# A change to a kernel

A Trainium2 kernel in raw Bass. Each change is traced through the code before it is run; then its result is given, and at the end why.

## The inputs

From the reference program:

~~~python
D_MODEL = 1024
BATCH = 1
SEQ = 512
DEPTH = 1
CHUNK = 64
Q_BLOCK = 128
HEAD_DIM = 64
N_DIFF_HEADS = 4
N_SB_HEADS = 8
DIFF_WIDTH = N_DIFF_HEADS * 2 * HEAD_DIM
SB_WIDTH = N_SB_HEADS * HEAD_DIM
MIX_WIDTH = DIFF_WIDTH + SB_WIDTH
IN_WIDTH = 3 * MIX_WIDTH
D_FF = 4 * D_MODEL
ROPE_THETA = 10000.0
NORM_EPS = 1e-6
N_MOD = 6
DEPTH_2 = 2
N_MIXERS = 2
EXPAND = 2
D_INNER = EXPAND * D_MODEL
CONV_WIDTH = 31
CONV_IN_PROJ = 3 * D_INNER
RET_HEADS = 4
RET_QK_DIM = D_MODEL // RET_HEADS
RET_V_DIM = D_INNER // RET_HEADS
RET_IN_PROJ = 2 * RET_HEADS * RET_QK_DIM + 2 * D_INNER
CHUNK_2 = 128
ROPE_BASE = 10000.0
EPS = 1e-6
N_CONV_LAYERS = (DEPTH_2 + 1) // 2
N_RET_LAYERS = DEPTH_2 // 2
_first_inputs = second_inputs
_narrow_inputs = second_inputs
M_HEADS = 8
M_DQK = 64
M_DV = 128
M_QK = M_HEADS * M_DQK
M_V = M_HEADS * M_DV
M_CONV = 4
S_HEADDIM = 64
S_INNER = D_MODEL
S_HEADS = S_INNER // S_HEADDIM
S_GROUPS = 4
S_STATE = 128
S_CONV = 4
D_FF_3 = 2752
FFN_CONV = 3
def setup_inputs(seed=0):
    out = dict(first_inputs(seed))
    for name, value in second_inputs(seed + 1).items():
        if name != "x":
            out[name + "_2"] = value
    for name, value in third_inputs(seed + 2).items():
        if name != "x":
            out[name + "_3"] = value
    return out
def setup_inputs(seed=0):
    import zlib
    import numpy as np
    out = dict(_drawn_inputs(seed))
    spreads = {}
    factors = {'mix_norm_g': 3.235, 'lambda_q1': 5.858, 'lambda_k2': 8.0, 'diff_subln_g': 4.43}
    for name, (base, spread) in spreads.items():
        noise = np.random.default_rng([zlib.crc32(name.encode()), seed]).standard_normal(out[name].shape)
        drawn = base * np.exp(spread * noise) if base else spread * noise
        out[name] = __import__('jax').numpy.asarray(drawn.astype(out[name].dtype))
    for name, factor in factors.items():
        out[name] = (out[name] * factor).astype(out[name].dtype)
    return out
~~~

## The kernel

This version passes the check below. Parts that the changes do not touch are left out, as marked.

~~~python
import math
from contextlib import ExitStack, contextmanager
import concourse.bass as bass
import numpy as np
from concourse import mybir
F32 = mybir.dt.float32
F32R = mybir.dt.float32r
I32 = mybir.dt.int32
ALU = mybir.AluOpType
ACT = mybir.ActivationFunctionType
AX_X = mybir.AxisListType.X
ds = bass.ds
P = 128
S = 512
# ... lines 15 to 17 left out
TW = 256
# ... lines 19 to 32 left out
def constants():
# ... lines 34 to 43 left out
    sq = {
# ... lines 45 to 54 left out
    squares = np.concatenate([sq[n] for n in CONST_SQ], 1)
    inv = (1.0 / (f(10000.0) ** (np.arange(0, 64, 2, dtype=f) / f(64)))).astype(f)
    ang = np.arange(S, dtype=f)[None, :] * np.tile(inv, 4)[:, None]
    rope = np.stack([np.cos(ang.astype(np.float64)), np.sin(ang.astype(np.float64))], 1).astype(f)
# ... lines 59 to 67 left out
    return {"squares": squares, "rope": rope, "decay": decay, "inv_freq": inv_freq,
# ... lines 69 to 81 left out
def col(st, name, c, rows=P):
# ... lines 83 to 138 left out
        before = meeting(nc, f"{name}{n}")
        for engine in ("sync", "gpsimd"):
# ... lines 141 to 144 left out
def stage(nc, *parts):
    assert not {s.num for s in FINISHED} & {s.num for s in CURRENT}
    with nc.allow_non_contiguous_dma(reason="a few columns of parameters"), nc.Block() as block:
# ... lines 148 to 161 left out
def load_parts(nc, st, t):
    ctx = ExitStack()
    (cleared, const_in, rows_in, x_in, turned, params_out, xt_turned, x_out,
     lam_done, c_in, c_act, squares_in, first_rows_in) = sems(
        nc, ctx, "ld", "cleared const_in rows_in x_in turned params_out xt_turned x_out lam_done c_in c_act "
# ... lines 167 to 170 left out
    moves, r, st.col0 = [], 0, {}
# ... lines 172 to 174 left out
        st.col0[name] = r
# ... lines 176 to 208 left out
    other_moves = [(dst, src) for n, dst, src in moves if n > 0]
    AT_ONCE, BEHIND_NORM = 14, 30
    tail_rows = n_rows - 5 * P
    part, behind_norm, beside_weights, columns, lam_part = (Part(c) for c in (ctx, *(ExitStack() for _ in range(4))))
    part.c_act = c_act
    part.first_turned = turned, 1
    @part.sync
    def _(sp):
        sp.dma_start(xt, t["x"][0].rearrange("(b p) n -> p b n", p=P)).then_inc(x_in, 16)
    @part.scalar
    def _(act):
        act.dma_start(st.small[:, 8:8 + KC], t["c"][0].rearrange("(k p) -> p k", p=P)).then_inc(c_in, 16)
        act.dma_start(st.squares[:, :, :].rearrange("p s n -> p (s n)"), t["squares"]).then_inc(squares_in, 16)
        act.wait_ge(cleared, 1)
        for dst, src in first_moves:
            act.dma_start(dst, src).then_inc(first_rows_in, 16)
        for dst, src in other_moves[:AT_ONCE]:
            act.dma_start(dst, src).then_inc(rows_in, 16)
        silu_c = st.small[:, 8:8 + KC]
        act.wait_ge(c_in, 16)
        act.activation(silu_c, silu_c, ACT.Silu).then_inc(c_act, 1)
        for c in range(KC):
            act.wait_ge(xt_turned, c + 1)
            act.activation(st.X[:, c, :], st.PS[:, c % 4, :], ACT.Copy).then_inc(x_out, 1)
    @behind_norm.scalar
    def _(act):
        for dst, src in other_moves[AT_ONCE:AT_ONCE + BEHIND_NORM]:
            act.dma_start(dst, src).then_inc(rows_in, 16)
    @beside_weights.sync
    def _(sp):
        sp.wait_ge(cleared, 1)
        for dst, src in other_moves[AT_ONCE + BEHIND_NORM:]:
            sp.dma_start(dst, src).then_inc(rows_in, 16)
        for n, name in enumerate(("lambda_q1", "lambda_k1", "lambda_q2", "lambda_k2")):
            sp.dma_start(lam[:, n, :], t[name].to_broadcast([P, 64])).then_inc(const_in, 16)
        sp.dma_start(st.inv_freq[:, :], t["inv_freq"]).then_inc(const_in, 16)
        for n, (name, h) in enumerate((("m_i_bias_3", M_HEADS), ("m_f_bias_3", M_HEADS),
                                       ("s_dt_bias_3", S_HEADS), ("s_a_log_3", S_HEADS))):
            sp.dma_start(st.heads[0:h, n:n + 1], t[name].rearrange("a h -> h a")).then_inc(const_in, 16)
        for half in range(2):
            sp.dma_start(st.skip[64 * half:64 * half + 64, :],
                         t["s_d_3"].rearrange("a (c h) -> a h c", h=2)[:, half, :]
                         .to_broadcast([64, 8])).then_inc(const_in, 16)
    @lam_part.scalar
    def _(act):
        act.wait_ge(lam_done, 1)
        act.activation(st.small[:, 2:4], st.small[:, 0:2], ACT.Exp).then_inc(lam_done, 1)
    @part.gpsimd
    def _(pool):
        pool.memset(rows.rearrange("p s n -> p (s n)"), 0.0).then_inc(cleared, 1)
    @part.tensor
    def _(pe):
        pe.wait_ge(squares_in, 16)
        pe.wait_ge(x_in, 16)
        for c in range(KC):
            if c >= 4:
                pe.wait_ge(x_out, c - 3)
            for b in range(NB):
                mm = pe.transpose(st.PS[:, c % 4, b * P:(b + 1) * P], xt[:, b, c * P:(c + 1) * P], st.ident)
            mm.then_inc(xt_turned, 1)
        pe.wait_ge(first_rows_in, 16 * len(first_moves))
        pe.transpose(st.PS[:, 7, 0:P], rows[:, 0, :], st.ident).then_inc(turned, 1)
    @part.vector
    def _(dve):
        for e, c in st.eps.items():
            ins = dve.memset(c, e)
        ins.then_inc(params_out, 1)
    @columns.tensor
    def _(pe):
        pe.wait_ge(rows_in, 16 * len(other_moves))
        for s in range(1, 8):
            mm = pe.transpose(st.PS[:, 4 + (s - 1) // 4, (s - 1) % 4 * P:(s - 1) % 4 * P + used[s]],
                              rows[0:used[s], s, :], st.ident[0:used[s], 0:used[s]])
        mm.then_inc(turned, 1)
    @columns.scalar
    def _(act):
        act.wait_ge(turned, 2)
        act.activation(st.params[:, P:5 * P], st.PS[:, 4, :], ACT.Copy)
        act.activation(st.params[:, 5 * P:n_rows], st.PS[:, 5, 0:tail_rows], ACT.Copy).then_inc(params_out, 1)
    @lam_part.vector
# ... lines 289 to 295 stand in the diff
        dve.drain()
        dve.tensor_reduce(st.small[:, 0:1], lam[:, 4, :], AX_X, ALU.add)
        dve.tensor_reduce(st.small[:, 1:2], lam[:, 5, :], AX_X, ALU.add).then_inc(lam_done, 1)
        dve.wait_ge(lam_done, 2)
        dve.tensor_tensor(st.small[:, 4:5], st.small[:, 3:4], st.small[:, 2:3], ALU.subtract)
        dve.drain()
        dve.tensor_scalar(st.neg_lam, st.small[:, 4:5], -LAMBDA_INIT, None, ALU.add)
        dve.tensor_scalar(st.subln, col(st, "diff_subln_g", 0), 1.0 - LAMBDA_INIT, None, ALU.mult)
    part.eps_in = params_out, 1
    return part, behind_norm, beside_weights, columns, lam_part
def modulation_parts(nc, st, t, c_act, first_turned, norm_sum):
    ctx = ExitStack()
    SLOT = lambda s: st.raw_slot(s) if s < 2 else LATER_SLOT(s - 2)
    LATER_SLOT = lambda s: st.spare[:, 4 * s:4 * s + 4, :].rearrange("p c (h n) -> p (c h) n", h=2)
    N, BY_PE = 4, 3
    landed = sems(nc, ctx, "ada", " ".join(f"landed{s}" for s in range(N)))
    free = sems(nc, ctx, "ada", " ".join(f"free{s}" for s in range(N)))
    asked, added, by_pe, later_added, later_summed = sems(
        nc, ctx, "ada", "asked added by_pe later_added later_summed")
    first = 2 * D // TW
    later = 6 * D // TW - first
    rounds, by_dve = first // N, [n for n in range(first) if n != BY_PE]
    silu_c = st.small[:, 8:8 + KC]
    sums = st.A[:, 24:24 + len(by_dve), :].rearrange("p c (h n) -> p (c h) n", h=2)
    later_sums = st.A[:, 24:32, :].rearrange("p c (h n) -> p (c h) n", h=2)
    odd_sum = st.extra[:, 0, 0:TW]
    w = t["ada_w"][0].rearrange("(k p) n -> p k n", p=P)
    part, rest, later_v = (Part(c) for c in (ctx, ExitStack(), ExitStack()))
    assert later % N == 0
    def load(sp, slot, s, turn, c0):
        sp.wait_ge(free[s], turn + 1)
        sp.sem_inc(asked, 1)
        sp.dma_start(slot, w[:, :, ds(c0, TW)]).then_inc(landed[s], 16)
    @part.sync
    def _(sp):
        for n in range(first):
            load(sp, SLOT(n % N), n % N, n // N, n * TW)
        sp.wait_ge(free[0], rounds + 1)
    def second_slot_free(sp):
        sp.wait_ge(free[1], rounds + 1)
    def load_later(sp, n):
        if n < 2:
            sp.wait_ge(free[2 + n], rounds + 1)
        load(sp, LATER_SLOT(n % N), n % N, n // N + rounds, (first + n) * TW)
    @part.gpsimd
    def _(pool):
        for s in range(N):
            pool.nop().then_inc(free[s], 1)
    @part.tensor
    def _(pe):
        column = lambda n, b: st.PS[:, 6, 2 * n + b:2 * n + b + 1]
        def add_up(k):
            pe.wait_ge(added, k + 1)
            for b in range(2):
                for odd in range(2):
                    mm = pe.matmul(column(by_dve[k], b), sums[:, 2 * k + odd, b * P:(b + 1) * P],
                                   st.ones[:, 0:1], start=(odd == 0), stop=(odd == 1))
            return mm
        pe.wait_ge(c_act, 1)
        add_up(0)
        for c in range(KC // 2):
            norm_sum(pe, c)
        pe.wait_ge(landed[BY_PE], 16)
        for b in range(2):
            for k in range(KC):
                mm = pe.matmul(column(BY_PE, b), SLOT(BY_PE)[:, k, b * P:(b + 1) * P], silu_c[:, k:k + 1],
                               start=(k == 0), stop=(k == KC - 1))
        mm.then_inc(free[BY_PE], 1)
        for c in range(KC // 2, KC):
            norm_sum(pe, c)
        for k in range(1, len(by_dve)):
            mm = add_up(k)
        mm.then_inc(by_pe, 1)
    def accumulate(dve, tile, even, odd):
        for k in range(KC):
            a = odd if k % 2 else even
            if k < 2:
                dve.tensor_scalar(a, tile[:, k, :], silu_c[:, k:k + 1], None, ALU.mult)
            else:
                dve.scalar_tensor_tensor(a, tile[:, k, :], silu_c[:, k:k + 1], a, ALU.mult, ALU.add)
# ... lines 376 to 431 left out
def norm_part(nc, st, name, src, width, eps, gain, shift=None, out=None, split=None, centre=False,
# ... lines 433 to 441 left out
    NSQ = 4
    TOTAL, SUMSQ = (st.PS[:, k, :] for k in banks)
    sq = scratch[:, 0:NSQ, :]
# ... lines 445 to 450 left out
    def _(pe):
# ... lines 452 to 458 left out
        for c in range(n):
            pe.wait_ge(squared, c + 1)
            pe.matmul(SUMSQ, st.ones, sq[:, c % NSQ, :], start=(c == 0), stop=(c == n - 1)).then_inc(added, 1)
    @part.scalar
    def _(act):
        act.drain()
        for c in range(n):
# ... lines 466 to 471 left out
            act.activation(sq[:, c % NSQ, :], src[c], ACT.Square).then_inc(squared, 1)
        act.wait_ge(added, n)
        act.activation(sq[:, 0, :], SUMSQ, ACT.Ln, bias=st.eps_col(eps), scale=1.0 / width)
        act.drain()
        act.activation(rstd, sq[:, 0, :], ACT.Exp, scale=-0.5).then_inc(rstd_in, 1)
# ... lines 477 to 559 left out
class EarlyNorm:
    def __init__(self, nc, st, name, src_seg, eps, gain, split, shift=None, inner=None, scratch=19):
        self.nc, self.st, self.src, self.eps, self.gain, self.split = nc, st, src_seg, eps, gain, split
# ... lines 563 to 576 left out
        self.sq = [[A[:, scratch + 2 + 2 * k + j, :] for j in range(2)] for k in range(n)]
# ... lines 578 to 582 left out
        src_seg.after = self.after_tile
# ... lines 584 to 588 left out
    def halves_of_squares(self, c):
        if c == 0:
            return self.acc
        if c >= 6:
            return [q[c - 6] for q in self.sq]
        return [self.st.PS[:, 4 + c % 2, :]] if not self.inner else [self.st.PS[:, 4 + k, :] for k in range(2)]
    def scalar(self, act):
        st, X = self.st, self.st.X
# ... lines 597 to 652 left out
    def vector(self, dve):
        st, X = self.st, self.st.X
# ... lines 655 to 657 left out
        if self.inner:
            e = self.inner[1]
            dve.wait_ge(self.total, self.last_total)
            dve.tensor_scalar(self.sq[1][0], self.sums[1], e, None, ALU.add)
            dve.tensor_scalar(self.acc[1], self.sums[1], e, None, ALU.add).then_inc(self.mixed, 1)
            dve.drain()
            dve.scalar_tensor_tensor(self.acc[0], self.sq[1][0], self.eps, self.sums[0],
# ... lines 665 to 688 left out
    def tensor_sums(self, pe):
        pe.wait_ge(self.added, 5)
        pe.wait_ge(self.squared, 8)
        for out, a, q in zip(self.sums, self.acc, self.sq):
# ... lines 693 to 696 left out
        st = self.st
# ... lines 698 to 712 left out
class CentredNorm:
    def __init__(self, nc, st, name, src_seg, eps, gain, bias, split, pre=None):
        self.st, self.src, self.gain, self.bias, self.split, self.pre = st, src_seg, gain, bias, split, pre
# ... lines 716 to 724 left out
        self.sq = [spare(3 + k) for k in range(4)]
        self.own = [spare(7), spare(9), spare(8), spare(9), spare(8), spare(9), spare(10), spare(11)]
        self.TOTAL, self.SUMSQ = st.PS[:, 4, :], st.PS[:, 5, :]
        src_seg.after = self.after_tile
# ... lines 729 to 745 left out
    def tensor(self, pe):
# ... lines 747 to 756 left out
        for c in range(KC):
            pe.wait_ge(self.squared, c + 1)
            pe.matmul(self.SUMSQ, ones, self.sq[c % 4], start=(c == 0 and not self.pre),
                      stop=(c == KC - 1)).then_inc(self.summed, 1)
    def scalar(self, act):
        st, X = self.st, self.st.X
# ... lines 763 to 770 left out
        for c in range(KC):
# ... lines 772 to 774 left out
            act.activation(self.sq[c % 4], X[:, c, :], ACT.Square).then_inc(self.squared, 1)
        act.wait_ge(self.summed, KC)
        act.activation(self.sq[0], self.SUMSQ, ACT.Ln, bias=st.eps_col(self.eps), scale=1.0 / D)
        act.drain()
        act.activation(self.rstd, self.sq[0], ACT.Exp, scale=-0.5).then_inc(self.rstd_in, 1)
# ... lines 780 to 804 left out
def vector_halves(st, dve, columns):
    dve.tensor_copy(st.vec[:, :, 0], columns)
    dve.drain()
    dve.tensor_tensor(st.vec[:, :, 1], columns, st.vec[:, :, 0].bitcast(F32), ALU.subtract)
# ... lines 809 to 832 left out
class Seg:
# ... lines 834 to 841 left out
    def posted_at(self, i, p):
        at = [q for q, ph in enumerate(self.phases) if ph.dve]
        return i * len(at) + (self.post0 + at.index(p) + 1)
    def staged_at(self, i, p):
        at = [q for q, ph in enumerate(self.phases) if ph.stages]
        return i * len(at) + (self.stage0 + at.index(p) + 1)
    def made_at(self, i, p):
        at = [q for q, ph in enumerate(self.phases) if ph.halves]
        return i * len(at) + (self.made0 + at.index(p) + 1)
# ... lines 851 to 912 left out
        before = sum((g.base + q) % 2 == slot for q in range(p))
# ... lines 914 to 1029 left out
                            out = acc[:, b // 2, (b % 2) * TW:(b % 2) * TW + TW]
                            lhs, rhs = x[0:rows, k, b * P:(b + 1) * P], w[0:rows, k, 0:TW]
                        else:
                            out = acc[0:m, b, :]
                            lhs, rhs = w[0:rows, k, b * P:b * P + m], x[0:rows, k, :]
                            if early:
                                rhs = (early.RH if x is hi else early.RL)[k]
                        mm = pe.matmul(out, lhs, rhs, start=(k == parts[0][0] and n == 0),
                                       stop=(k == parts[-1][0] and n == 2))
                mm.then_inc(multiplied, 1)
        run(steps, "tensor", pe, seg)
    @part.scalar
    def _(act):
        for s in range(SLOTS):
            act.nop().then_inc(freed[s], 1)
        def round_stage(g, ph, i, p):
            act.wait_ge(made, g.made_at(i, p))
            act.activation(ph.halves[0][:, ds(i * 4 + 2 * p, 2), :], st.stage[:, p, :, :],
                           ACT.Copy).then_inc(rounded, 1)
        def seg(g):
            if not any(ph.act or ph.halves for ph in g.phases):
                return
            for t, turn, slot, i, p in seg_tiles(act, g):
                ph = g.phases[p]
                if not ph.act:
                    if ph.halves:
                        round_stage(g, ph, i, p)
                    if ph.act_more:
                        ph.act_more(act, i, p)
                    continue
                if ph.order == "dve+act":
                    act.wait_ge(posted, g.posted_at(i, p))
                else:
                    act.wait_ge(multiplied, t + SLOTS + 1)
                acc = acc_of(slot)
                if g.early is not None and isinstance(t, int) and t == g.base:
                    act.wait_ge(g.early.made, g.early.first_made)
                    acc = g.early.first
                ins = ph.act(act, acc, i, p)
                ins.then_inc(staged if ph.stages else freed[slot], 1)
                if ph.order == "gate":
                    act.drain().then_inc(freed[slot], 1)
                if ph.halves:
                    round_stage(g, ph, i, p)
                if ph.act_more:
                    ph.act_more(act, i, p)
        run(steps, "scalar", act, seg)
    return part
def to_chunks(st, c0, func=ACT.Copy, scale=1.0, step=4):
    def act(e, acc, i, p):
        return e.activation(st.A[:, ds(i * step + (c0 + 2 * p), 2), :], acc, func, scale=scale)
    return act
def to_tokens(view):
    def act(e, acc, i, p):
        return e.activation(view[:, :, ds(i * (2 * TW) + p * TW, TW)],
                            acc.rearrange("p b (h n) -> p (b h) n", h=2), ACT.Copy)
    return act
def staged_copy(st, func):
    def act(e, acc, i, p):
        return e.activation(st.stage[:, p, :, :], acc, func)
    return act
def on_stage(st, prod):
    def dve(e, acc, i, p):
        return prod(e, st.stage[:, p, :, :], acc, i, p)
    return dve
def add_to_x(st, gate=None, x_scale=1.0):
    def dve(e, acc, i, p):
        for b in range(2):
            x = st.X[:, ds(i * 4 + (2 * p + b), 1), :]
            a = acc[:, b:b + 1, :]
            if gate is not None:
                ins = e.scalar_tensor_tensor(x, a, gate[:, ds(i * 4 + (2 * p + b), 1)], x, ALU.mult, ALU.add)
            else:
                ins = e.scalar_tensor_tensor(x, x, x_scale, a, ALU.mult, ALU.add)
        return ins
    return dve
def chunks(t, a, n):
    return [t[:, a + c, :] for c in range(n)]
def rope_parts(nc, st, t, tables_free, groups=((0, 4, 1), (5, 2, 6), (3, 7))):
    ctx = ExitStack()
# ... lines 1110 to 1116 stand in the diff
    def _(sp):
        sp.wait_ge(*tables_free)
        sp.dma_start(st.spare[:, 0:2, :], t["rope"]).then_inc(tables_in, 16)
    def group(chunks_of):
        part = Part(ExitStack())
# ... lines 1122 to 1129 stand in the diff
            dve.wait_ge(tables_in, 16)
            for c in chunks_of:
                dve.wait_ge(rotated, ORDER.index(c) + 1)
                dve.tensor_tensor(SINED(c), ROTATED(c), sin, ALU.mult).then_inc(by_sin, 1)
                dve.tensor_tensor(st.A[:, c, :], st.A[:, c, :], cos, ALU.mult)
            dve.drain()
            for c in chunks_of:
                dve.tensor_tensor(st.A[:, c, :], st.A[:, c, :], SINED(c), ALU.add).then_inc(done, 1)
            dve.drain()
        return part
    return tables, [group(g) for g in groups], lambda h: (done, max(ORDER.index(h), ORDER.index(4 + h)) + 1)
def attention_part(nc, st, rope_done, hi, lo):
    ctx = ExitStack()
    (scored, maxed, exped, weighted, turned, wt_copied, summed, squared, ss_in, rstd_in, head_out) = sems(
        nc, ctx, "diff", "scored maxed exped weighted turned wt_copied summed squared ss rstd head_out")
    z_in, logged, sp_in, joined, suffixed, a_in, pv_done, pair_out, opened, hi_in, lo_in = sems(
        nc, ctx, "stick", "z logged softplus joined suffixed a pv pair_out opened hi lo")
    later_of, first_of = (lambda h: 2 * h + 1), (lambda h: 2 * h + 2)
    DH, SH, scale = DIFF_W // P, 8, 64 ** -0.5
    last = DH * NB
    E = lambda n, m: st.A[:, 24 + 2 * (n % 2) + m, :]
    WT = lambda n: st.A[:, 28 + n % 2, :]
    SQ, LN, RSTD = st.A[:, 30, :], st.spare[:, 0, :], st.A[:, 31, :]
    cols = lambda n: st.cols[:, 16 * (n % 2):16 * (n % 2) + 16]
    TURNED, D_OUT, S_OUT = st.PS[:, 5, :], st.PS[:, 6, :], st.PS[:, 7, :]
    SCORES = lambda m: st.PS[:, 3 + m, :]
    AREA = 1280
    START = (0, 512, 1024, 896)
    flat = lambda a: a.rearrange("p c n -> p (c n)")[:, 0:AREA]
    Z, L, SP, AW = flat(st.PS[:, 0:3, :]), flat(st.spare[:, 1:4, :]), flat(st.spare[:, 4:7, :]), flat(st.spare[:, 7:10, :])
    JOINED = st.spare[:, 10, 0:2 * P]
    first, later = (lambda a: a[:, 0:S]), (lambda a: a[:, S:AREA])
    def area(a, b, i=None):
        i = b if i is None else i
        return a[:, START[b] + (i - b) * P:START[b] + (NB - b) * P]
    SPLIT = (4, 0, 5, 1, 6, 2, 7, 3)
    RESULT = [st.A[:, c if c < 4 else 8 + c, :] for c in range(KC)]
    part = Part(ctx)
    part.ready = lambda k: (lo_in, SPLIT.index(k) + 1)
    part.k_order = SPLIT
    part.first_head_done = head_out, 1
    @part.tensor
    def _(pe):
        def scores(n):
            h, qb = divmod(n, NB)
            if qb == 0:
                pe.wait_ge(*rope_done(h))
            if n >= 1:
                pe.wait_ge(exped, n)
            for m in range(2):
                mm = pe.matmul(SCORES(m)[:, 0:(qb + 1) * P], st.A[64 * m:64 * m + 64, h, qb * P:(qb + 1) * P],
                               st.A[64 * m:64 * m + 64, 4 + h, 0:(qb + 1) * P], start=True, stop=True)
            mm.then_inc(scored, 1)
        def turn(n):
            h, qb = divmod(n, NB)
            pe.wait_ge(weighted, n + 1)
            if n >= 1:
                pe.wait_ge(wt_copied, n)
            if qb == 1 and h:
                pe.wait_ge(rstd_in, h)
            for kb in range(qb + 1):
                mm = pe.transpose(TURNED[:, kb * P:(kb + 1) * P], E(n, 0)[:, kb * P:(kb + 1) * P], st.ident)
            mm.then_inc(turned, 1)
        def weigh(n):
            h, qb = divmod(n, NB)
            pe.wait_ge(wt_copied, n + 1)
            if qb == 0 and h:
                pe.wait_ge(squared, h)
            for kb in range(qb + 1):
                mm = pe.matmul(D_OUT[:, qb * P:(qb + 1) * P], st.A[:, 8 + kb, h * P:(h + 1) * P],
                               WT(n)[:, kb * P:(kb + 1) * P], start=(kb == 0), stop=(kb == qb))
            if qb == NB - 1:
                mm.then_inc(summed, 1)
        def square_sum(h):
            pe.wait_ge(squared, h + 1)
            pe.wait_ge(wt_copied, min(NB * h + NB + 1, last))
            pe.matmul(TURNED, st.ones, SQ, start=True, stop=True).then_inc(ss_in, 1)
        def logits(h, blocks):
            c, half = h // 2, slice(64 * (h % 2), 64 * (h % 2) + 64)
            for b in blocks:
# ... lines 1210 to 1223 left out
        def later_sums(h):
            pe.wait_ge(sp_in, later_of(h))
            for b in (1, 2, 3):
                for i in range(b, NB):
                    pe.matmul(area(Z, b, i), st.sq["neg_upper"] if i == b else st.sq["neg_ones"],
# ... lines 1229 to 1231 left out
        def first_sums(h):
            pe.wait_ge(sp_in, first_of(h))
            pe.matmul(area(Z, 0), st.sq["neg_upper"], area(SP, 0), start=False, stop=False, skip_group_check=True)
            pe.matmul(Z[:, P:2 * P], st.sq["neg_ones"], area(SP, 1)[:, 0:P],
                      start=False, stop=False, skip_group_check=True)
            if h < SH - 1:
                pe.wait_ge(joined, h + 1)
                pe.matmul(Z[:, 2 * P:S], st.sq["neg_ones"], JOINED, start=False, stop=False, skip_group_check=True)
            else:
                pe.matmul(Z[:, 2 * P:S], st.sq["neg_ones"], area(SP, 1, 2),
                          start=False, stop=False, skip_group_check=True)
                for i in (2, 3):
                    pe.matmul(area(Z, 0, i), st.sq["neg_ones"], area(SP, i),
# ... lines 1245 to 1367 left out
    def _(dve):
        def later_max(h):
# ... lines 1370 to 1375 left out
            dve.tensor_tensor(one, one, st.sq["strict"], ALU.mult)
            two = SP[:, START[3]:START[2] + P].rearrange("p (a n) -> p a n", n=P)
            dve.tensor_tensor(two, two, st.sq["strict"].unsqueeze(1).to_broadcast([P, 2, P]), ALU.mult)
            dve.drain().then_inc(sp_in, 1)
        def first_max(h):
# ... lines 1381 to 1386 left out
            dve.tensor_tensor(one, one, st.sq["strict"], ALU.mult)
            dve.drain().then_inc(sp_in, 1)
        def maxima(n):
            dve.wait_ge(scored, n + 1)
            w = (n % NB + 1) * P
            for m in range(2):
                dve.tensor_tensor(SCORES(m)[:, w - P:w], SCORES(m)[:, w - P:w], st.sq["diff_mask"], ALU.add)
# ... lines 1394 to 1411 left out
        def low(c):
            dve.wait_ge(hi_in, SPLIT.index(c) + 1)
# ... lines 1414 to 1662 left out
def mlstm_part(nc, st):
# ... lines 1664 to 1762 left out
    def _(dve):
# ... lines 1764 to 1789 left out
        dve.tensor_tensor(causal, st.sq["strict"], st.ident, ALU.add)
# ... lines 1791 to 2183 left out
def param(st, name, c, m=P):
    return st.params[0:m, ds(c + st.col0[name], 1)]
def conv_tiles(st, w, rhs, n, col0, dst, name, bias, taps, first=0):
# ... lines 2187 to 2327 left out
        if rem:
            segs.append(pair(g, 2 * full, 1, rem, None))
        def made(k, segs=segs, full=full):
            return segs[0].result_ready(k) if k < 2 * full else segs[1].result_ready(k - 2 * full)
        steps += segs
        steps.append(tiles(wd, B, 4, 0, row0=g * D, rows=rows, ready=made,
                           dve=add_to_x(st, x_scale=ALPHA if g == 0 else 1.0)))
    return steps
def program(nc, t, out, stop=None):
    ctx = ExitStack()
    st = Store()
    FINISHED.clear()
    CURRENT.clear()
    def sb(name, shape, dt=F32):
        return ctx.enter_context(nc.sbuf_tensor(name, shape, dt))
    with ctx:
        base = -(-nc.sbuf_base // 32) * 32
        st.Bh, st.Bl = sb("Bh", [P, KC, S], F32R), sb("Bl", [P, KC, S], F32R)
        st.spare = nc.alloc_sbuf_tensor_at("spare", [P, 2 * KC, S], F32, offset=base)
        assert nc.sbuf_base >= base + 2 * KC * S * 4
        st.X = sb("X", [P, KC, S])
        early = -(-nc.sbuf_base // 32) * 32
        st.A = sb("A", [P, 32, S])
        st.early = nc.alloc_sbuf_tensor_at("early", [P, 2 * KC, S], F32R, offset=early)
        assert nc.sbuf_base == early + 32 * S * 4
        st.raw = sb("raw", [P, 8, S])
        st.Wh, st.Wl = sb("Wh", [P, SLOTS, KC, TW], F32R), sb("Wl", [P, SLOTS, KC, TW], F32R)
        st.Hh, st.Hl = sb("Hh", [P, KC, S], F32R), sb("Hl", [P, KC, S], F32R)
        st.params = sb("params", [P, 8 * P])
        st.squares = sb("squares", [P, len(CONST_SQ), P])
        st.round_sq = sb("round_sq", [P, 3, P], F32R)
        st.ident_r, st.causal_neg_r, st.strict_neg_r = (st.round_sq[:, k, :] for k in range(3))
        st.small = sb("small", [P, 16])
        st.cols = sb("cols", [P, 128])
        mod = sb("mod", [P, 64])
        st.heads = sb("heads", [16, 8])
        st.skip = sb("skip", [P, 8])
        st.inv_freq = sb("inv_freq", [P, 1])
        misc = sb("misc", [P, 8])
        st.extra = sb("extra", [P, 2, S])
        st.vec = sb("vec", [P, KC, 2], F32R)
        st.vec_sum = sb("vec_sum", [P, 8])
        st.gain_3_4 = sb("gain_3_4", [P, 2 * KC])
        st.PS = ctx.enter_context(nc.psum_tensor("PS", [P, 8, S], F32))
        st.mod, st.gain = mod[:, 0:48], mod[:, 48:64]
        st.neg_lam, st.subln = misc[:, 0:1], misc[:, 1:2]
        st.eps = {1e-6: misc[:, 2:3], 1e-5: misc[:, 3:4], 1e-5 * 1e-6: misc[:, 4:5]}
        st.eps_col = lambda e: st.eps[e]
        st.sq = {n: st.squares[:, k, :] for k, n in enumerate(CONST_SQ)}
        st.ident, st.ones = st.sq["ident"], st.sq["ones"]
        st.raw_slot = lambda s: st.raw[:, 4 * s:4 * s + 4, :].rearrange("p c (h n) -> p (c h) n", h=2)
        st.stage = st.A[:, 28:32, :].rearrange("p (s b) n -> p s b n", s=2)
        A = lambda a, n: chunks(st.A, a, n)
        X = chunks(st.X, 0, KC)
        H, B = (st.Hh, st.Hl), (st.Bh, st.Bl)
        halves = lambda pair: (chunks(pair[0], 0, KC), chunks(pair[1], 0, KC))
        both = (chunks(st.Hh, 0, 8) + chunks(st.Bh, 0, 8), chunks(st.Hl, 0, 8) + chunks(st.Bl, 0, 8))
        pcols = lambda name, n, first=0: [col(st, name, first + c) for c in range(n)]
        mcols = lambda k: [st.mod[:, 8 * k + c:8 * k + c + 1] for c in range(KC)]
        gcols = lambda k: [st.gain[:, 8 * k + c:8 * k + c + 1] for c in range(KC)]
        tokens = lambda a, n: st.A[:, a:a + n, :].rearrange("p (b c) n -> p b (c n)", b=NB)
        def first_steps():
            load, behind_norm, beside_weights, columns, lam_part = load_parts(nc, st, t)
            norm_sums, norm1, norm_sum, norm1_ready = first_norm_parts(
                nc, st, X, 1e-6, gcols(0), mcols(0), *halves(H), A(0, 8), st.A[:, 16:22, :], load.eps_in)
            mod_products, mod_rest, load_later, mod_later, mod_sums, mod_end, slot_read = modulation_parts(
                nc, st, t, load.c_act, load.first_turned, norm_sum)
            w_in = t["w_in"][0]
            v = tokens(20, 4)
            dq = tiles(w_in, H, 2, 0, act=to_chunks(st, 0), ready=norm1_ready)
            dk = tiles(w_in, H, 2, 512, act=to_chunks(st, 4))
            dv = tiles(w_in, H, 2, 1024, mode="tokens", act=to_tokens(tokens(8, 4)))
            sq = tiles(w_in, H, 2, 1536, act=to_chunks(st, 12, scale=0.125))
            sk = tiles(w_in, H, 2, 2048, act=to_chunks(st, 16))
            sv = [tiles(w_in, H, 1, 2560 + n * TW, mode="tokens", act=to_tokens(v[:, :, n * TW:(n + 1) * TW]))
                  for n in range(2)]
            beside = ((), (0, 1, 2, 3), (), (), (4,), (5, 6), (7,), (8, 9), (10,), (11, 12), (13,), (14, 15))
            for seg, at in ((dq, 0), (dk, 2), (dv, 4), (sq, 6), (sk, 8), (sv[0], 10), (sv[1], 11)):
                seg.beside_load = lambda sp, i, p, at=at: [load_later(sp, n) for n in beside[at + p]]
            dq.beside_load = lambda sp, i, p: mod_products.second_slot_free(sp) if p == 0 else [load_later(sp, n) for n in beside[1]]
# ... lines 2408 to 2415 stand in the diff
            def _(dve):
                vector_halves(st, dve, st.mod[:, 24:32])
                a, b = (st.col0[name] for name in ("final_norm_g", "conv_norm_2"))
                dve.tensor_tensor(st.gain_3_4[:, 0:KC], st.params[:, a:a + KC], st.params[:, b:b + KC], ALU.mult)
                dve.tensor_scalar(st.gain_3_4[:, KC:2 * KC], st.params[:, a:a + KC], D ** -0.5, None, ALU.mult)
            return part
        def squared_relu(e, s, acc, i, p):
            return e.scalar_tensor_tensor(s, acc, 0.0, s, ALU.max, ALU.mult)
        def second_steps(attention, done):
            w_out = tiles(t["w_out"][0], H, 4, 0, dve=add_to_x(st, st.mod[:, 16:24]), ready=attention.ready)
            w_out.k_order = attention.k_order
            norm2 = EarlyNorm(nc, st, "n2", w_out, 1e-6, gcols(1), halves(H), shift=mcols(3))
            ffn = []
            for q in range(FF1 // D):
                up = tiles(t["w_ff1"][0], H, 4, q * D, act=staged_copy(st, ACT.Relu),
                           dve=on_stage(st, squared_relu), halves=B, ready=None if q else norm2.ready)
                if q == 0:
                    up.early = norm2
                ffn += [up, tiles(t["w_ff2"][0], B, 4, 0, row0=q * D, dve=add_to_x(st, st.mod[:, 40:48]),
                                  ready=up.result_ready)]
            rstd3 = st.A[:, 28, :]
            norm4 = EarlyNorm(nc, st, "n4", ffn[-1], 1e-6, [st.gain_3_4[:, c:c + 1] for c in range(KC)], halves(H),
                              inner=([st.gain_3_4[:, KC + c:KC + c + 1] for c in range(KC)], 1e-6, rstd3,
                                     pcols("final_norm_g", 8)))
            def rescale(pool):
                pool.wait_ge(norm4.rstd_in, 3)
                for c in range(KC):
                    pool.wait_ge(norm4.gained, c + 1)
                    pool.tensor_tensor(st.X[:, c, :], st.X[:, c, :], rstd3, ALU.mult).then_inc(norm4.rescaled, 1)
            def rescaled():
                part = Part(ExitStack())
                part.vector(lambda dve: dve.wait_ge(norm4.rescaled, KC))
                return part
            clearing, conv_in = conv_module_steps(nc, st, t["conv_w_in_2"][0], H, rescale)
            conv_in.ready, conv_in.early = norm4.ready, norm4
            norm5 = norm_part(nc, st, "n5", A(0, 16), D_INNER, 1e-6, pcols("conv_ln_g_2", 16),
                              pcols("conv_ln_b_2", 16), centre=True, silu=True, times=A(16, 16),
                              split=both, scratch=st.spare[:, 10:16, :], src_ready=conv_in.chunk_ready,
                              banks=(0, 1), banks_free=conv_in.all_posted)
            conv_out = [tiles(t["conv_w_out_2"][0], rhs, 4, 0, row0=n * D, dve=add_to_x(st),
                              ready=lambda k, n=n: norm5.ready(8 * n + k)) for n, rhs in enumerate((H, B))]
            norm6 = EarlyNorm(nc, st, "n6", conv_out[-1], 1e-6, pcols("ret_norm_2", 8), halves(H))
            rw = t["ret_w_in_2"][0]
            queries = tiles(rw, H, 4, 0, act=to_chunks(st, 0), order="gate", ready=norm6.ready)
            queries.early = norm6
            keys = tiles(rw, H, 4, 1024, act=to_chunks(st, 8, scale=256 ** -0.5), order="gate")
            tables, sines, turn = rotary_parts(
                nc, st, t, norm5.ready(15), lambda c: queries.act_ready(c) if c < 8 else keys.act_ready(c - 8))
            retention, release = retention_part(nc, st, t)
            return [
                shift_columns(), w_out, zeroing(done, attention.first_head_done), norm2.part, *ffn, norm4.part, clearing, conv_in, norm5,
                rescaled(), conv_out[0], tables, conv_out[1], norm6.part, sines, queries, keys, turn,
                tiles(rw, H, 8, 2048, mode="tokens", act=to_tokens(tokens(16, 16))),
                *apart(nc, "ret", retention)[:-1], release]
        w3 = t["w_in_3"][0]
        M_QK, M_V = 512, 1024
        at_v, at_o, at_i = 2 * M_QK, 2 * M_QK + M_V, 2 * M_QK + 2 * M_V
        at_z = at_i + 2 * M_HEADS
        at_xbc = at_z + D
        at_dt = at_xbc + 2 * D
        at_ga = at_dt + S_HEADS
        at_gb = at_ga + D
        def rows_to(c, n):
            def act(e, acc, i, p):
                return e.activation(st.A[0:n, c, :], acc[0:n, 0, :], ACT.Copy)
            return act
        def third_steps():
            o = st.A[:, 16:32, :].rearrange("p (b i) n -> p b i n", i=4)
            def gate(e, acc, i, p):
                return e.activation(st.A[:, 2 * p:2 * p + 2, :], acc, ACT.Silu)
            def gated_o(first):
                return lambda i, p: o[:, 2 * p:2 * p + 2, ds(i + first, 1), :].rearrange("p b i n -> p (b i) n")
            def to_parts(e, acc, i, p):
                g = st.A[:, 2 * p:2 * p + 2, :]
                e.tensor_tensor(g, g, gated_o(0)(i, p), ALU.mult)
                e.drain()
                hi = st.Bh[:, ds(i * 4 + 2 * p, 2), :]
                e.tensor_copy(hi, g)
                e.drain()
                return e.tensor_tensor(st.Bl[:, ds(i * 4 + 2 * p, 2), :], g, hi.bitcast(F32), ALU.subtract)
# ... lines 2496 to 2561 left out
        attention = steps[-1]
        more = second_steps(attention, [*start, *steps[:-1]])
        steps += more[:-1] + [zeroing([attention, *more[:-3]])] + more[-1:] + third_steps()
# ... lines 2565 to 2580 left out
~~~

## The check

Each version is built for the chip and then run in the instruction-level simulator with its race detector on. The run must end, and the outputs must be finite and agree with the reference within bounds. A version can fail by a data race, a semaphore race, a deadlock, NaN or inf, wrong values, a read of memory that it has not written, or a refusal by the build. The simulator fills memory that was never written with NaN and refuses most reads of bytes that still belong to an earlier tile.

## Change 1, to the kernel above

~~~diff
--- before.py
+++ after.py
@@ -289,7 +289,6 @@
     def _(dve):
         for k, name in enumerate(("ident", "causal_neg", "strict_neg")):
             dve.tensor_copy(st.round_sq[:, k, :], st.sq[name])
-        dve.wait_ge(params_out, 2)
         dve.wait_ge(const_in, 16 * n_const)
         dve.tensor_tensor(lam[:, 4, :], lam[:, 0, :], lam[:, 1, :], ALU.mult)
         dve.tensor_tensor(lam[:, 5, :], lam[:, 2, :], lam[:, 3, :], ALU.mult)
@@ -1110,7 +1109,8 @@
     tables_in, rotated, by_sin, done = sems(nc, ctx, "rope", "tables_in rotated by_sin done")
     cos, sin = st.spare[:, 0, :], st.spare[:, 1, :]
     ORDER = [c for g in groups for c in g]
-    ROTATED = lambda c: st.PS[:, (4, 5, 7)[ORDER.index(c) % 3], :]
+    BANK = (4, 5, 7, 4, 5, 7, 5, 7)
+    ROTATED = lambda c: st.PS[:, BANK[ORDER.index(c)], :]
     SINED = lambda c: st.spare[:, 2 + ORDER.index(c) % 3, :]
     tables = Part(ctx)
     @tables.sync
@@ -1122,8 +1122,9 @@
         @part.tensor
         def _(pe):
             for c in chunks_of:
-                if ORDER.index(c) >= 3:
-                    pe.wait_ge(by_sin, ORDER.index(c) - 2)
+                n = ORDER.index(c)
+                if BANK[n] in BANK[:n]:
+                    pe.wait_ge(by_sin, max(k for k in range(n) if BANK[k] == BANK[n]) + 1)
                 pe.matmul(ROTATED(c), st.sq["rot"], st.A[:, c, :], start=True, stop=True).then_inc(rotated, 1)
         @part.vector
         def _(dve):
@@ -2408,8 +2409,8 @@
             rope_tables, rope, rope_done = rope_parts(nc, st, t, slot_read)
             attention = attention_part(nc, st, rope_done, *halves(H))
             return (load, norm_sums, behind_norm, mod_products, mod_rest), [
-                norm1, mod_later, dq, beside_weights, columns, dk, dv, mod_sums[0], sq, mod_sums[1], sk, mod_sums[2], sv[0], rope[0],
-                mod_sums[3], sv[1], rope_tables, rope[1], mod_sums[4], rope[2], lam_part, mod_end, attention]
+                norm1, lam_part, mod_later, dq, beside_weights, columns, dk, dv, mod_sums[0], sq, mod_sums[1], sk, mod_sums[2], sv[0], rope[0],
+                mod_sums[3], sv[1], rope_tables, rope[1], mod_sums[4], rope[2], mod_end, attention]
         def shift_columns():
             part = Part(ExitStack())
             @part.vector
~~~

### Trace

1. The hunks in order.
 - Hunk 1: `dve.wait_ge(params_out, 2)` leaves `lam_part.vector`. The part touches `st.round_sq`, `lam`, `st.small[:, 0:5]`, `st.neg_lam`, `st.subln`, and `col(st, "diff_subln_g", 0)` in `st.params`.
 - Hunk 2: `ROTATED` takes its bank from `BANK = (4, 5, 7, 4, 5, 7, 5, 7)` instead of a period of three.
 - Hunk 3: PE's wait on `by_sin` is computed from `BANK`.
 - Hunk 4: `lam_part` moves from behind `rope[2]` to directly behind `norm1`, ahead of `mod_later`, `dq`, `beside_weights` and `columns`.

2. Hunks 1 and 4, deadlock question. The vector stream now blocks at `dve.wait_ge(const_in, 16 * n_const)` before its `mod_later` work. The increments come from `beside_weights.sync`, behind `dq` on the SP stream. Does SP need later vector work to get through `dq`?
 The beside table gives `dq` at=0 and `dk` at=2, so `dq` has two tiles, p=0 and p=1. `st.raw_slot(s)` gives two raw slots (8 chunks, 4 each), so each tile takes one slot once.
 At p=0 the side call is `second_slot_free`: `free[1] >= rounds + 1`. `first = 2048 // 256 = 8`, N=4 and rounds=2, so the value is 3: one nop and two products.
 At p=1 the calls are `load_later` 0 to 3. n=0 waits free[2]>=3, then free[0]>=3; n=1 waits free[3]>=3 and free[1]>=3; n=2 and n=3 wait free[2] and free[3]>=3, since `n // N + rounds` is 2. All are met by the first eight products, in `mod_products`, which stands in the starting tuple before `norm1`. One of slot 3's increments is PE's `mm.then_inc(free[BY_PE], 1)`, also in `mod_products`. No increment from `mod_later` is needed.

3. SP then reaches `beside_weights`: `sp.wait_ge(cleared, 1)` is met by Pool's memset. Its DMAs wait on nothing else. The printed const moves are 4 lambda, 1 inv_freq, 4 heads and 2 skip, 11 in all; the assignment of `n_const` is left out and unchanged. The wait asks for the full count, so partial DMA completions are harmless: the Trainium skill's DMA page says that only the full increment means the data has landed. The lines with the raw-slot waits of the tile loader are left out, but a first use of each of two slots needs no vector release of a previous `dq` tile.

4. The scalar side of `lam_part` waits `lam_done >= 1`, then its Exp raises it to 2. Vector raises 1 after the second reduction, then waits 2. ACT's `behind_norm` DMAs are in the starting tuple, and `columns.scalar` is now behind the Exp without feeding it. The ring closes: SP issues, vector sums, ACT exponentiates, vector finishes. Had the removed wait stayed, vector would have waited for `columns.scalar`, which now stands behind `lam_part`'s scalar wait for `lam_done >= 1`, and so on vector's own later work. The removal therefore belongs to the move.

5. What did the removed wait protect? `params_out` reaches 1 after the eps memsets and 2 after `columns.scalar` has written `st.params[:, P:n_rows]`. The only params read in `lam_part` is `col(st, "diff_subln_g", 0)`. Now it stands before `columns` in the step list. If that name's column is at or above 128, the read meets unwritten bytes or is unordered with the write in `columns`. If it is below 128, it belongs to the first rows: `first_moves` land, `pe.transpose(st.PS[:, 7, 0:P], rows[:, 0, :], st.ident)` raises `turned` to 1, and `load.first_turned` goes to `modulation_parts`, whose copy into `st.params[:, 0:P]` is in left-out lines. `columns.scalar` starts at column P, so somebody earlier writes 0 to 127.

6. Which side is the name on? `st.col0[name] = r` is assigned in order of a list that is left out. The first block must serve `norm1`, so it holds first-layer parameters. Widths for the first layer: `ada_b` 48 columns (6*1024/128), each 1024-wide gain 8, and `diff_subln_g` 1 (col 0 with 128 entries). 48 + 8 + 8 + 8 + 1 = 73, below 128 if that layer's parameters lead. The printed lines do not settle the order, so no fault is shown; this stays the chief risk.

7. Other accesses of the moved part. `dve.tensor_copy(st.round_sq[:, k, :], st.sq[name])` reads `squares`. PE waits `squares_in` before its first transpose, and the norm's results that vector consumes before this point come through PE, so the load is ordered. `st.round_sq` is its own allocation.
 `lam` slots 4 and 5 are written before slots of the same tile are used elsewhere; its base is left out. The `dve.drain()` calls stay between dependent operations: products before reductions, subtract before the add. That matters, because the skill's VectorE page says program order alone does not make a same-engine read after write safe. `st.small[:, 0:5]` is disjoint from `silu_c` in columns 8 to 15. `neg_lam` and `subln` are written once, well before attention reads them.

8. Hunks 2 and 3. ORDER is (0,4,1,5,2,6,3,7). Banks by index: 0→4, 1→5, 2→7, 3→4, 4→5, 5→7, 6→5, 7→7.
 - Indices 0 to 2: first use in rope, no `by_sin` wait, as before.
 - Index 3: last user 0, wait 1. Index 4: wait 2. Index 5: wait 3. All equal the old values.
 - Index 6: last user of bank 5 is 4, wait 5. Index 7: last user of bank 7 is 5, wait 6.
 `by_sin` rises by one per index in ORDER after the vector read of `ROTATED(c)`, so each count names the right read. Index 6's wait of 5 is met inside group 1, before group 2 on vector: no cycle.

9. Do banks 5 and 7 collide with attention? SCORES use 3 and 4, TURNED 5, D_OUT 6, S_OUT 7. `scores(0)` waits only `rope_done(0)`, which is done>=2, so PE may write bank 4 while vector reads indices 6 and 7. Those now sit in 5 and 7, so the overlap is harmless. The last rope read of bank 4 is index 3, by_sin 4, and PE has passed by_sin>=5 at index 6 before attention. This closes for bank 4.
 For bank 5: `turn(0)` waits `weighted >= 1`, downstream of `maxima` on vector, which follows `rope[2]` with its drain. S_OUT follows later vector softplus work such as `sp_in`; some feeding lines are left out. `SINED` is untouched: its slots still turn modulo 3.

10. `mod_end` now follows `rope[2]` directly. Nothing in `lam_part` fed it in the printed lines, and bank 6 is outside the new BANK list.

11. Weighing. The bank remap and its waits close at by_sin 5 and 6. The early `const_in` wait closes because SP passes the two `dq` tiles on increments from before `norm1`. The riskiest access is the `diff_subln_g` read with `params_out, 2` removed; it is sound if that column is among the first 128, where the first transpose supplies it ahead of `norm1`. The first-layer widths make that likely, though the deciding list is left out. The remap of the last rope group fits the earlier attention start, and no printed line shows a failure. Forecast: pass, with an unwritten or unordered params read as the alternative.

Verdict before the run: it passes the check (chance of passing: 69 in 100).

### Result

The version passed the check. It also gave the right result on a Trainium2 chip.

## Why change 1 passed

A near version failed with a data race:

~~~text
PsumBankConflict: PSUM bank conflict (core 0): DVE READ(PS) and the earlier PE WRITE(PS) both use PSUM bank 4, partitions 0-31, and nothing orders them: the earlier instruction is PE instruction #902 and engine DVE is only synchronized with PE instructions through #899.
Prior Instruction I-2072 :  PE Matmult out=[dt.float32@PS_set+2048:[[4096, 128], [1, 128]]] in=[dt.float32@A_set+1050624:[[16384, 64], [1, 128]], dt.float32@A_set+1048576:[[16384, 64], [1, 128]]] start_tensor_calc=True stop_tensor_calc=True tile_size=(64, 128) tile_position=(64, 0)  update:S[diff_scored]++1
[cut]
~~~

From that version to this one:

~~~diff
--- before.py
+++ after.py
@@ -1110,5 +1110,6 @@
     cos, sin = st.spare[:, 0, :], st.spare[:, 1, :]
     ORDER = [c for g in groups for c in g]
-    ROTATED = lambda c: st.PS[:, (4, 5, 7)[ORDER.index(c) % 3], :]
+    BANK = (4, 5, 7, 4, 5, 7, 5, 7)
+    ROTATED = lambda c: st.PS[:, BANK[ORDER.index(c)], :]
     SINED = lambda c: st.spare[:, 2 + ORDER.index(c) % 3, :]
     tables = Part(ctx)
@@ -1122,6 +1123,7 @@
         def _(pe):
             for c in chunks_of:
-                if ORDER.index(c) >= 3:
-                    pe.wait_ge(by_sin, ORDER.index(c) - 2)
+                n = ORDER.index(c)
+                if BANK[n] in BANK[:n]:
+                    pe.wait_ge(by_sin, max(k for k in range(n) if BANK[k] == BANK[n]) + 1)
                 pe.matmul(ROTATED(c), st.sq["rot"], st.A[:, c, :], start=True, stop=True).then_inc(rotated, 1)
         @part.vector
~~~

The place most easily broken is PSUM bank 4 at the start of attention. `scores(0)` waits only on `rope_done(0)`, which is `done >= 2`. It then writes `SCORES(1)`, which is bank 4, while vector may still be working on the last rope group.

With the period-three banks, index 6 (chunk 3) sat in bank 4, and nothing PE waited on covered its read: index 7 waited only for `by_sin` 5. The near version's message shows that race. The PE write updates `diff_scored`, lies at element 2048 = 4 × 512 and has tile position (64, 0), so it is the m = 1 score. The DVE read is that of `ROTATED(3)`: index 7's wait for `by_sin` 5 covers rope's other bank-4 reads, indices 0 and 3, and the diff that removes the race changes the bank of indices 6 and 7 alone.

`BANK = (4, 5, 7, 4, 5, 7, 5, 7)` moves index 6 to bank 5. Bank 4's last rope read is then index 3, which raises `by_sin` to 4, and PE passes `by_sin >= 5` at index 6 before attention. Bank 5's next attention writer, `turn(0)`, waits for `weighted`.

The deciding rule is in the message and the Trainium skill's PSUM page: two engines on one bank and quadrant must be ordered. The kernel before the change also has the period-three banks and `done >= 2`; the printed lines do not show what protected it.

The trace in hindsight. Step 9 decided it: bank 4's last rope read is index 3, `by_sin` 4, and PE has passed 5. Step 8's waits recount correctly (1, 2, 3, 5, 6). The pass settles, for the simulator, step 6's doubt that `diff_subln_g` might lie past column 127: nothing would then order the `columns` write before the read. Steps 2, 3, 5, 6, 7, 9 and 10 leaned partly on left-out lines, among them `n_const`, the copy of the first params, the column order, the base of `lam`, the feeders of `S_OUT`, and `mod_end`. The trace did not say that the old bank map left index 6 exposed to the first scores.

To carry over. When a step is moved or PSUM banks are reassigned, take each bank's last read in the outgoing part and check that the next part's first writer waits for that read, not merely for the data it consumes.
